# Two-layer transformer with gated linear attention, differential attention and convolutional feed-forward

A Trainium2 kernel in Tile, and a series of changes to it. Each change is traced through the code, then its result is given.

Each layer projects the tokens in `XH` and `XL` (high and low parts in F32R), runs gated linear attention and differential attention, applies the output projection, and ends with a convolutional feed-forward network. Outside `Blocks`, projection weights arrive in `RAW` by DMA and are split by `prep` into rotating slots of `WH` and `WL`, or into rows of `MH` and `ML` for slots 4 and up. Matmuls accumulate in eight PSUM banks; the first `NC` column pairs of the up-projection run as direct blocks, and the rest as seven-product block multiplications in `Blocks`. Normalisation and operand preparation are generators in `front`, `side` and `idle`, which `pump`, `need` and `drain` step between matmul blocks. The written order fixes which value each access sees, and generated semaphores enforce it between engines.

## The inputs

The reference program's inputs, by name, type and shape:

~~~text
x_prompt: float32 [1, 1024, 1024]
x_sample: float32 [1, 64, 1024]
cache_k: float32 [2, 1, 4, 256, 128]
cache_v: float32 [2, 1, 4, 256, 128]
state_gla: float32 [2, 1, 4, 64, 128]
state_conv: float32 [2, 1, 2, 5632]
t5_table: float32 [32, 4]
w_in: float32 [2, 1024, 3088]
w_gate_up: float32 [2, 16, 256]
b_gate_up: float32 [2, 256]
gla_norm: float32 [2, 128]
lam_params: float32 [2, 4, 64]
diff_norm: float32 [2, 128]
w_out: float32 [2, 1024, 1024]
ln_mix_pre: float32 [2, 1024]
ln_mix_post: float32 [2, 1024]
ln_ffn_pre: float32 [2, 1024]
ln_ffn_post: float32 [2, 1024]
w_ffn_up: float32 [2, 1024, 5632]
conv_w: float32 [2, 3, 5632]
conv_b: float32 [2, 5632]
w_ffn_down: float32 [2, 2816, 1024]
~~~

## The kernel

This version passes the check below. Parts that the changes do not touch are left out, as marked.

~~~python
import math
from collections import deque
from contextlib import ExitStack
import concourse.bass as bass
import concourse.tile as tile
from concourse import mybir
from concourse.masks import make_identity
from concourse._compat import with_exitstack
F32 = mybir.dt.float32
F32R = mybir.dt.float32r
U8 = mybir.dt.uint8
AF = mybir.ActivationFunctionType
ALU = mybir.AluOpType
AX = mybir.AxisListType
D = 1024
SEQ = 1024
DEC = 64
PAST = 256
T = SEQ + DEC
DEPTH = 2
FF = 2816
F2 = 2 * FF
NF = FF // 128
EPS = 1e-6
GROUPS = ((0, 384), (384, 384), (768, 320))
WSLOT = 1088
O_QG, O_KG, O_VG, O_RG, O_GD, O_QD, O_KD, O_VD = 0, 256, 512, 1024, 1536, 1552, 2064, 2576
NK = SEQ + PAST + DEC
BIG = 1.0e30
NC = 3
HT = T // 2
Q = HT // 2
NP = 7 * (NF - NC)
SKIPS = (0, 1, 2)
CHUNKS = ((0, 4), (4, 8), (8, 12), (12, 15), (15, 18))
def t5_bucket(rel):
    n = abs(rel)
    base = 16 if rel > 0 else 0
    if n < 8:
        return base + n
    edges = (8, 12, 16, 23, 32, 46, 64, 91)
    return base + 7 + sum(1 for e in edges if n >= e)
@with_exitstack
def hybrid_kernel(ctx: ExitStack, tc: tile.TileContext,
                  x_prompt, x_sample, cache_k, cache_v, state_gla, state_conv, t5_table,
                  w_in, w_gate_up, b_gate_up, gla_norm, lam_params, diff_norm, w_out,
                  ln_mix_pre, ln_mix_post, ln_ffn_pre, ln_ffn_post,
                  w_ffn_up, conv_w, conv_b, w_ffn_down,
                  y_prompt, y_sample, k_prompt, v_prompt, gla_prompt, conv_prompt,
                  k_sample, v_sample, gla_sample, conv_sample):
    nc = tc.nc
    sb = ctx.enter_context(tc.tile_pool(name="sb", bufs=1))
    pp = ctx.enter_context(tc.tile_pool(name="pp", bufs=1, space=bass.MemoryType.PSUM))
    dr = ctx.enter_context(tc.tile_pool(name="dr", bufs=1, space=bass.MemoryType.DRAM))
    ctx.enter_context(tc.manual_schedule())
    XH = sb.tile([128, 8, T], F32R, name="XH")
    XL = sb.tile([128, 8, T], F32R, name="XL")
    MH = sb.tile([128, 4, T], F32R, name="MH")
    ML = sb.tile([128, 4, T], F32R, name="ML")
    WH = sb.tile([128, 4 * WSLOT], F32R, name="WH")
    WL = sb.tile([128, 4 * WSLOT], F32R, name="WL")
    RAW = sb.tile([128, 2 * WSLOT], F32, name="RAW")
    ACC = sb.tile([128, 8 * T], F32, name="ACC")
    IDR = sb.tile([128, 128], F32R, name="IDR")
    IDN = sb.tile([128, 128], F32, name="IDN")
    RB = sb.tile([128, T], F32, name="RB")
    SQ = sb.tile([128, T], F32, name="SQ")
    TMP = sb.tile([128, 3088], F32, name="TMP")
    OGT = sb.tile([128, 768], F32, name="OGT")
    MSK = sb.tile([128, 2, 128], U8, name="MSK")
    VC = sb.tile([128, DEPTH, 300], F32, name="VC")
    CO = sb.tile([128, 2, 2, 44], F32, name="CO")
    HALO = sb.tile([128, 4, 2], F32, name="HALO")
    ONE = sb.tile([128, 1], F32, name="ONE")
    EPC = sb.tile([128, 1], F32, name="EPC")
    NEGH = sb.tile([128, 4], F32, name="NEGH")
    RS = sb.tile([128, 9], F32, name="RS")
    SML = sb.tile([128, 64], F32, name="SML")
    LAM = sb.tile([128, DEPTH], F32, name="LAM")
    PS = pp.tile([128, 8, 512], F32, name="PS")
    XS = dr.tile([128, 8, T], F32, name="XS")
    QSd = dr.tile([4, 2, 128, T], F32, name="QSd")
    KSd = dr.tile([4, 2, 128, NK], F32, name="KSd")
    VSd = dr.tile([T, 512], F32, name="VSd")
    BNR = dr.tile([4, 129 * 383], F32, name="BNR")
    BND = dr.tile([4, 128, 512], F32, name="BND")
    YD = dr.tile([NF, 128, T], F32, name="YD")
    accv = ACC.rearrange("p (k t) -> p k t", k=8)
    psf = PS.rearrange("p b n -> p (b n)")
    clock = {"pe": 0.0, "dve": 0.0}
    def mm(out, lhsT, rhs, **kw):
        n = 1
        for d in rhs.shape[1:]:
            n *= d
        clock["pe"] += max(0.107, n / 2400.0) if rhs.dtype == F32R else max(0.214, n / 600.0)
        nc.tensor.matmul(out, lhsT, rhs, **kw)
    def flip(out, in_, idn):
        clock["pe"] += 0.109
        nc.tensor.transpose(out, in_, idn)
    act = nc.scalar.activation
    class Vector:
        def __getattr__(self, name):
            op = getattr(nc.vector, name)
            def run(out, *a, **kw):
                n = 1
                for d in (a[0] if name == "tensor_reduce" else out).shape[1:]:
                    n *= d
                clock["dve"] = max(clock["dve"], clock["pe"] - 2.0) + 0.07 + n / 960.0
                return op(out, *a, **kw)
            return run
    V = Vector()
    def f(ap):
        return ap.bitcast(F32)
    pend = []
    side = deque()
    ring = {"banks": (0, 1, 2), "i": 0}
    def bank():
        b = ring["banks"][ring["i"] % len(ring["banks"])]
        ring["i"] += 1
        return b
# ... lines 121 to 127 left out
    def flush():
        while pend:
            pend.pop(0)()
        low_parts()
    front = deque()
    idle = deque()
    def step(q, i=0):
# ... lines 135 to 142 left out
        return v if wait else None
    def pump(n=1, ahead=1.5):
        while front and clock["pe"] >= front[0][1]:
            step(front)
        while n and side and clock["pe"] >= side[0][1] and clock["dve"] < clock["pe"] + ahead:
            step(side)
            n -= 1
        for i, e in enumerate(idle):
            if clock["pe"] >= e[1]:
                step(idle, i)
                break
        low_parts()
    def beside(gen, q=None):
        (side if q is None else q).append([gen, 0.0, None])
    def soon(gen, key, more=0.0):
        front.append([gen, max(clock["pe"] + 1.0, clock["dve"] + 0.5) + more, key])
    done = set()
    def push(key):
        for i, e in enumerate(front):
            if e[2] == key:
                step(front, i)
                break
    def need(key):
        while key not in done:
            for i, e in enumerate(front):
                if e[2] == key:
                    step(front, i)
                    break
            else:
                wait = step(side)
                if wait:
                    need(wait)
    def drain():
        while front or side or idle:
            step(front or side or idle)
    units = []
    st = {"dma": 0, "prep": 0, "t32": 0, "spill": 0}
    def add_unit(dma, slot):
        units.append((dma, slot))
        return len(units) - 1
    def fm_unit(w, c0, slot):
        return add_unit(lambda raw: nc.sync.dma_start(
            raw[:, :1024].rearrange("p (k c) -> p k c", k=8),
            w[:, c0:c0 + 128].rearrange("(k p) c -> p k c", p=128)), slot)
# ... lines 187 to 199 left out
    def down_unit(w, r0, slot):
        return add_unit(lambda raw: nc.sync.dma_start(raw[:, :1024], w[r0:r0 + 128, :]), slot)
    def part_unit(w, ja, jb, m, slot):
        n = jb - ja
        units.append((lambda raw: nc.sync.dma_start(
# ... lines 205 to 207 left out
    def fetch(n):
        while st["dma"] <= min(n, len(units) - 1):
            u = st["dma"]
            units[u][0](RAW[:, (u % 2) * WSLOT:(u % 2 + 1) * WSLOT])
            st["dma"] += 1
# ... lines 213 to 220 left out
    def wsl(hl, u, a, n):
        s = units[u][1]
        if any(x[0] == u for x in lows):
            low_parts()
        if s >= 4:
            return (MH, ML)[hl][:, s - 4, a:a + n]
        return (WH, WL)[hl][:, s * WSLOT + a:s * WSLOT + a + n]
    def width(u):
        return units[u][2] if len(units[u]) > 2 else 1024
    def prep(u, a, b):
        fetch(u)
        low_parts()
        src = RAW[:, (u % 2) * WSLOT + a:(u % 2) * WSLOT + b]
        hi, lo = wsl(0, u, a, b - a), wsl(1, u, a, b - a)
        act(hi, src, AF.Copy)
        lows.append((u, lo, src, f(hi), b == width(u)))
    def want(n):
        n = min(n, len(units) - 1)
        while st["prep"] <= n:
            u = st["prep"]
            prep(u, st.pop("part", 0), width(u))
            st["prep"] += 1
            if u + 1 not in held:
                fetch(u + 1)
    def want_part(b):
        prep(st["prep"], 0, b)
        st["part"] = b
    PASSES = ((0, 0), (0, 1), (1, 0))
    def fm_block(u, g, rhs, evict, passes=PASSES, cut=8):
        t0, n = GROUPS[g]
        b = bank()
        i = 0
        for ks in (range(cut), range(cut, 8)):
            for w, hl in passes:
                for k in ks:
                    mm(PS[:, b, :n], wsl(w, u, k * 128, 128), rhs(k, hl, t0, n),
                       start=i == 0, stop=i == 23)
                    i += 1
        defer(lambda: evict(b))
    def tt(t):
        return t * 128 if t < 8 else T - 128
# ... lines 262 to 271 left out
    def xrhs(k, hl, t0, n):
        return (XH, XL)[hl][:, k, t0:t0 + n]
# ... lines 274 to 298 left out
    def cw(l, i, u):
        c = i * 44 + u
        return VC[:, l, c:c + 1]
    def cb(l, u):
        return VC[:, l, 132 + u:133 + u]
    def ln(l, i, k):
        return VC[:, l, 264 + i * 8 + k:265 + i * 8 + k]
    lay = []
    sl = {"n": 0}
    def nxt(k=1):
        v = sl["n"] % 4
        sl["n"] += k
        return v
    for l in range(DEPTH):
        L = {}
        W = w_in[l]
        L["base"] = sl["n"] % 4
        def kq(h, slots):
            L["kd", h] = fm_unit(W, O_KD + h * 128, slots[0])
            L["qd", h] = fm_unit(W, O_QD + h * 128, slots[1])
        kq(0, (nxt(), nxt()))
        kq(1, (nxt(), nxt()))
        kq(2, (4, 5))
        L["vg0"] = slab_units(W, O_VG, nxt(2), extra=O_GD)
        L["rg0"] = slab_units(W, O_RG, nxt(2))
        L["kg0"] = fm_unit(W, O_KG, nxt())
        L["qg0"] = fm_unit(W, O_QG, nxt())
        L["vd0"] = slab_units(W, O_VD, nxt(2))
        L["vg1"] = slab_units(W, O_VG + 256, nxt(2))
        L["rg1"] = slab_units(W, O_RG + 256, nxt(2))
        L["kg1"] = fm_unit(W, O_KG + 128, nxt())
        L["qg1"] = fm_unit(W, O_QG + 128, nxt())
        L["vd1"] = slab_units(W, O_VD + 256, nxt(2))
        kq(3, (nxt(), nxt()))
        L["wo"] = [(m, fm_unit(w_out[l], m * 128, nxt())) for m in (0, 1, 2, 3, 4, 5, 6, 7, 0, 1, 2, 3, 4, 5, 6, 7)]
        for j in range(NC):
            L["up", j] = fm_unit(w_ffn_up[l], j * 128, nxt())
            fm_unit(w_ffn_up[l], FF + j * 128, nxt())
        L["prod"] = [nxt() for _ in range(NP)]
        for c, (ja, jb) in enumerate(CHUNKS):
            for m in range(8):
                L["dnc", c, m] = part_unit(w_ffn_down[l], ja, jb, m, nxt())
            nxt(c in SKIPS)
        held.update((L["dnc", 0, 0], L["dnc", 0, 1]))
        for j in range(18, NF):
            L["dn", j] = down_unit(w_ffn_down[l], j * 128, nxt())
        held.add(L["wo"][1][1])
        lay.append(L)
    def ssum(g, b):
        for j in range(3):
            t0 = tt(3 * g + j)
            mm(PS[:, b, j:j + 1], SQ[:, t0:t0 + 128], ONE, start=True, stop=True)
    def rstd(g, b, dst):
        act(dst, PS[:, b, 0:3], AF.Identity, scale=1.0 / D, bias=EPC)
        nc.gpsimd.tensor_tensor(dst, dst, NEGH[:, 0:3], ALU.pow)
    def bcast(g, b, src):
        for j in range(3):
# ... lines 356 to 358 left out
        if g < 2:
            act(RB[:, t0:t0 + n], PS[:, b, :n], AF.Copy)
        else:
            act(RB[:, t0:t0 + 256], PS[:, b, :256], AF.Copy)
            act(RB[:, SEQ:T], PS[:, b, 320:384], AF.Copy)
    def residual(g):
        t0, n = GROUPS[g]
        nc.sync.dma_start(f(XH[:, :, t0:t0 + n]), XS[:, :, t0:t0 + n])
    def acc_norm(g):
        c = SML[:, 3 * (g % 2):3 * (g % 2) + 3]
        ssum(g, 5)
        rstd(g, 5, c)
        yield 1.6
        bcast(g, 6, c)
        done.add(("acc", g))
        yield
    def chain(l, g, which, tag):
# ... lines 376 to 383 left out
        def a(k):
            return accv[:, k, t0:t0 + n]
# ... lines 386 to 397 left out
        if which == 1:
# ... lines 399 to 410 left out
            while (tag, "rs", g) not in done:
                yield tag, "rs", g
            def low(k):
                x = XH[:, k, t0:t0 + n]
                V.tensor_tensor(XL[:, k, t0:t0 + n], a(k), f(x), ALU.subtract)
# ... lines 416 to 454 left out
        def x_half(i, b):
            turn(f(XH), i, b)
            act(stages[i], PS[:, b], AF.Copy)
# ... lines 458 to 493 left out
    XST = ACC[:, 0:4096].rearrange("p (r c) -> p r c", r=4)
    XWT = ACC[:, 4096:6144].rearrange("p (r c) -> p r c", r=2)
    XTT = ACC[:, 6144:8192].rearrange("p (r c) -> p r c", r=2)
# ... lines 497 to 526 left out
    def spill_buf():
        st["spill"] += 1
        i = st["spill"] % 4
        return (MH, ML)[i % 2][:, 2 + i // 2]
# ... lines 531 to 554 left out
    def lam_cols():
        ORW = TMP[0:1, 2562:2690]
# ... lines 557 to 576 left out
    TB = sb.tile([128, 128], F32, name="TB")
# ... lines 578 to 585 left out
    E = [ACC[:, i * T:(i + 1) * T] for i in range(3)]
    GV = ACC[:, 3264:5568].rearrange("p (t c) -> p t c", t=9)
    GR = ACC[:, 5568:7872].rearrange("p (t c) -> p t c", t=9)
    SR = ACC[:, 7872:8384].rearrange("p (r c) -> p r c", r=4)
    KE = ACC[:, 8384:8640].rearrange("p (r c) -> p r c", r=2)
    GDT = SQ
    T32 = TMP[:, 0:768].rearrange("p (r c) -> p r c", r=2)
    KOUT = TMP[:, 768:1152]
    ASB = TMP[:, 1152:1664].rearrange("p (r h c) -> p r h c", r=2, h=2)
    VEV = TMP[:, 1664:2176].rearrange("p (r c) -> p r c", r=2)
    SPB = TMP[:, 1664:2432]
    OG = OGT.rearrange("p (r c) -> p r c", r=3)
    GDS = TMP[:, 3072:3088]
    WGU = TMP[0:16, 2720:2848]
    SST = TMP[:, 2720:2848]
    SQJ = TMP[:, 2848:2976]
    DECC = TMP[:, 2976:2993]
    GL = TMP[:, 2993:3010]
# ... lines 604 to 643 left out
        def bk(t, i):
            return 4 + 2 * (t % 2) + i
# ... lines 646 to 728 left out
        def ev(b):
            act(GV[:, t], PS[:, b, 0:256], AF.Copy, scale=RS[:, t:t + 1])
            if p == 0:
                act(GDS, PS[:, b, 256:272], AF.Copy, scale=RS[:, t:t + 1])
# ... lines 733 to 739 left out
        def ev(b):
            act(GR[:, t], PS[:, b, 0:256], AF.Copy, scale=RS[:, t:t + 1])
# ... lines 742 to 744 left out
        def ev(b):
            for i in (1, 2):
                e = E[i][:, t0:t0 + n]
                V.tensor_tensor(e, PS[:, b, :n], e, ALU.mult)
# ... lines 749 to 751 left out
        def ev(b):
            e = E[0][:, t0:t0 + n]
            V.scalar_tensor_tensor(e, PS[:, b, :n], 0.125, e, ALU.mult, ALU.mult)
# ... lines 755 to 766 left out
    def next_t32(n):
        st["t32"] += 1
        return T32[:, st["t32"] % 2, :n]
    def ev_qd(l, h, g):
        t0, n = GROUPS[g]
        def ev(b):
            x = next_t32(n)
            V.scalar_tensor_tensor(x, PS[:, b, :n], -0.125, RB[:, t0:t0 + n], ALU.mult, ALU.mult)
            split_out(x, n, [(0, n, QSd[h, :, :, t0:t0 + n])], h == 3)
# ... lines 776 to 778 left out
        def ev(b):
            x = next_t32(n)
            V.tensor_tensor(x, PS[:, b, :n], RB[:, t0:t0 + n], ALU.mult)
            cols = [(0, n, t0)] if g < 2 else [(0, 256, t0), (256, 64, SEQ + PAST)]
            split_out(x, n, [(a, w, KSd[h, :, :, c:c + w]) for a, w, c in cols], h == 3)
            def kout():
                b2 = bank()
                for j in range(3):
                    w = 64 if 3 * g + j == 8 else 128
                    flip(PS[:w, b2, j * 128:(j + 1) * 128], x[:, j * 128:j * 128 + w], IDN)
                if g < 2:
                    act(KOUT, PS[:, b2, 0:384], AF.Copy)
                    nc.scalar.dma_start(k_prompt[l, 0, h, t0:t0 + 384].rearrange("(a p) c -> p a c", p=128),
                                      KOUT.rearrange("p (a c) -> p a c", a=3))
                else:
                    act(KOUT[:, 0:256], PS[:, b2, 0:256], AF.Copy)
                    act(KOUT[0:64, 256:384], PS[0:64, b2, 256:384], AF.Copy)
                    nc.gpsimd.dma_start(k_prompt[l, 0, h, t0:t0 + 256].rearrange("(a p) c -> p a c", p=128),
                                      KOUT[:, 0:256].rearrange("p (a c) -> p a c", a=2))
                    nc.gpsimd.dma_start(k_sample[l, 0, h], KOUT[0:64, 256:384])
            later.append(kout)
# ... lines 800 to 806 left out
    def cache_prep(l):
        c = TMP[:, 1664:2176].rearrange("p (h a c) -> p h a c", h=2, a=2)
        def load(h):
            nc.sync.dma_start(c[:, h % 2], cache_k[l, 0, h].rearrange("(a p) c -> p a c", p=128))
        load(0)
# ... lines 812 to 821 left out
        def ev(b):
            x = VEV[:, t % 2]
            act(x, PS[:, b, 0:256], AF.Copy, scale=RS[:, t:t + 1])
            x3 = x.rearrange("p (h c) -> p h c", h=2)
            if t < 8:
                nc.sync.dma_start(v_prompt[l, 0, 2 * s:2 * s + 2, t * 128:(t + 1) * 128].rearrange("h t c -> t h c"), x3)
                nc.sync.dma_start(VSd[t * 128:(t + 1) * 128, s * 256:(s + 1) * 256], x)
            else:
                nc.sync.dma_start(v_sample[l, 0, 2 * s:2 * s + 2].rearrange("h t c -> t h c"), x3[64:])
                nc.sync.dma_start(VSd[SEQ:T, s * 256:(s + 1) * 256], x[64:])
# ... lines 832 to 852 left out
    def kcols(k, k0, n):
        return k[0][:, k0:k0 + n] if k0 < SEQ else k[1][:, k0 - SEQ:k0 - SEQ + n]
    VB = ACC[:, 0:2816].rearrange("p (r t c) -> p r t c", r=2, t=11)
    P0 = ACC[:, 2816:5888].rearrange("p (r c) -> p r c", r=3)
    P1 = ACC[:, 5888:7936].rearrange("p (r c) -> p r c", r=2)
    AT = TMP[:, 0:2048].rearrange("p (r c) -> p r c", r=2)
    OD = TMP[:, 2048:2560].rearrange("p (r c) -> p r c", r=4)
    OSQ = TMP[:, 2560:2688]
# ... lines 861 to 883 left out
    C_STEPS = (0, 1, 1, 1, 1)
    PERMS = ((8, 2, 3, 4, 6, 5, 7, 1, 0),) * 3 + ((2, 1, 0, 4, 6, 5, 7, 3, 8),)
    WANTS = (27, 27)
    def phase_b(l, wo, head_hook, after=lambda: None):
        items = [(h, i) for h in range(4) for i in PERMS[h]]
        half = []
        for h, i in items:
            small_k = i < 4 or i == 8
            half.append(sum(1 for x in half if x is not None) % 2 ^ 1 if small_k else None)
        def geom(j):
            h, i = items[j]
            if i == 8:
                return 64, 320, SEQ, 0, [(0, SEQ, 128, None), (128, SEQ + 128, 192, 0)]
            K = (i + 1) * 128
            w = min(256, K)
            far = K - w
            n0 = far if far <= 256 else min(512, far - (256 if far > 512 else 0))
            base = 512 - n0 if far > 256 else 0
            pieces = [(base, 0, n0, None)] if far else []
            if far > n0:
                pieces.append((512, n0, far - n0, None))
            pieces.append((base + far, far, w, 256 - w))
            return 128, K, i * 128, base, pieces
        def sview(j, m):
            rows, K, q0, base, pieces = geom(j)
            o = m * 1024 + base + 512 * (half[j] or 0)
            return psf[:rows, o:o + K]
        def S(j, m):
            h, i = items[j]
            rows, K, q0, base, pieces = geom(j)
            q, kh, kl, bn = stacks(l, h)
            lq = q[m][:, q0:q0 + rows]
# ... lines 916 to 923 left out
        def small(j, a, n=1):
            o = 16 + (j % 6) * 8 + a
            return SML[:geom(j)[0], o:o + n]
        def MIN(j, m):
            V.tensor_reduce(small(j, m), sview(j, m), AX.X, ALU.min)
        def EXP(j, m):
            rows, K = geom(j)[:2]
            dst = (P0[:rows, j % 3, :K], P1[:rows, j % 2, :K])[m]
            act(dst, sview(j, m), AF.Exp, bias=small(j, m), scale=-1.0, accum_out=small(j, 2 + m))
        def C1(j):
            V.reciprocal(small(j, 4, 2), small(j, 2, 2))
        def C2(j):
            V.tensor_scalar(small(j, 6), small(j, 2), small(j, 5), LAM[:geom(j)[0], l:l + 1], ALU.mult, ALU.mult)
# ... lines 937 to 966 left out
        def O1(j):
            rows = geom(j)[0]
            act(OD[:rows, j % 4], PS[:rows, 6 + j % 2, 0:128], AF.Copy, scale=small(j, 4))
        def O2(j):
            rows = geom(j)[0]
            act(OSQ[:rows], OD[:rows, j % 4], AF.Square, accum_out=small(j, 7))
# ... lines 973 to 979 left out
        def OT(j):
            rows = geom(j)[0]
            flip(PS[:, 6 + j % 2, 128:128 + rows], OD[:rows, j % 4], IDN[:rows, :rows])
        def oh(j):
            rows, K, q0 = geom(j)[:3]
            return (items[j][0], slice(q0, q0 + rows), PS[:, 6 + j % 2, 128:128 + rows], VC[:, l, 299:300])
        def OHH(j):
            h, q, src, dn = oh(j)
            act(XL[:, h, q], src, AF.Copy, scale=dn)
# ... lines 989 to 991 left out
        N = len(items)
# ... lines 993 to 1010 left out
    EX = TMP[:, 0:772].rearrange("p (r c) -> p r c", r=2)
# ... lines 1012 to 1019 left out
    def sq_add(src, g, first):
        t0, n = GROUPS[g]
        sq = SQ[:, t0:t0 + n]
        if first:
            act(sq, src, AF.Square)
# ... lines 1025 to 1031 left out
    def ev_wo(m, g, first, last):
        t0, n = GROUPS[g]
        def ev(b):
            act(accv[:, m, t0:t0 + n], PS[:, b, :n], AF.Copy)
            sq_add(PS[:, b, :n], g, first)
            if last:
                sq_flush()
        return ev
    CV = TMP[:, 772:2316].rearrange("p (r c) -> p r c", r=4)
    fl = {"q": [], "n": 0}
    def ffn_step(l, new):
        q = fl["q"]
        q.insert(0, new)
        mid = q[1] if len(q) > 1 else None
        del q[3:]
        tail = []
        if new is not None:
            b, j, s, g = new["b"], new["j"], new["s"], new["g"]
            t0, n = GROUPS[g]
            u = j + s * NF
            fl["n"] += 1
            e = EX[:, fl["n"] % 2]
            hal = HALO[:, 2 * (j % 2) + s]
            if g == 0:
                V.memset(e[:, 0:2], 0.0)
            else:
                V.tensor_copy(e[:, 0:2], hal)
            if g < 2:
                act(e[:, 2:2 + n], PS[:, b, :n], AF.Copy)
                tail.append((hal, e[:, n:n + 2]))
                w = n
            else:
                V.tensor_copy(e[:, 258:260], VC[:, l, 176 + u:176 + u + 45:44])
                act(e[:, 2:258], PS[:, b, :256], AF.Copy)
                act(e[:, 260:324], PS[:, b, 256:320], AF.Copy)
                tail.append((CO[:, 0, :, u], e[:, 256:258]))
                tail.append((CO[:, 1, :, u], e[:, 322:324]))
                w = 322
            c = CV[:, fl["n"] % 4, 0:w]
            act(c, e[:, 0:w], AF.Identity, bias=cb(l, u), scale=cw(l, 0, u))
            new.update(e=e, c=c, w=w, u=u, t0=t0, n=n)
        if mid is not None:
            e, c, w, u = mid["e"], mid["c"], mid["w"], mid["u"]
            V.scalar_tensor_tensor(c, e[:, 1:1 + w], cw(l, 1, u), c, ALU.mult, ALU.add)
        for a in tail:
            V.tensor_copy(*a)
        if mid is not None:
            V.scalar_tensor_tensor(c, e[:, 2:2 + w], cw(l, 2, u), c, ALU.mult, ALU.add)
            if mid["s"] == 0:
                act(c, c, AF.Gelu_apprx_tanh)
            else:
                y, n, g = q[2]["c"], mid["n"], mid["g"]
                if g < 2:
                    V.tensor_tensor(y[:, :n], y[:, :n], c, ALU.mult)
                else:
                    V.tensor_tensor(y[:, :256], y[:, :256], c[:, :256], ALU.mult)
                    V.tensor_tensor(y[:, 256:320], y[:, 258:322], c[:, 258:322], ALU.mult)
                nc.gpsimd.dma_start(YD[mid["j"], :, mid["t0"]:mid["t0"] + n], y[:, :n])
    def fresh(l):
        for k in range(4):
            b11, b12 = accv[:, k, :HT], accv[:, k, HT:]
            b21, b22 = accv[:, k + 4, :HT], accv[:, k + 4, HT:]
            V.tensor_tensor(b11, b12, b11, ALU.subtract)
            act(MH[:, k, :HT], b11, AF.Copy)
            yield
            V.tensor_tensor(b12, b22, b12, ALU.subtract)
            V.tensor_tensor(b22, b22, b11, ALU.subtract)
            act(MH[:, k, HT:], b22, AF.Copy)
            yield
            V.tensor_tensor(ML[:, k, :HT], b11, f(MH[:, k, :HT]), ALU.subtract)
            V.tensor_tensor(b21, b21, b22, ALU.subtract)
            yield
            V.tensor_tensor(ML[:, k, HT:], b22, f(MH[:, k, HT:]), ALU.subtract)
            yield
        done.add(("fresh", l))
        yield
    T3 = WH.rearrange("p (a k t) -> p a k t", a=2, k=4)
    def late_split(i):
        k = i % 4
        if i < 4:
            src, hi, lo = accv[:, k, HT:], T3[:, 0, k], T3[:, 1, k]
        else:
            src, hi, lo = accv[:, k + 4, :HT], XH[:, k, HT:], XL[:, k, HT:]
        act(hi, src, AF.Copy)
        return lambda: V.tensor_tensor(lo, src, f(hi), ALU.subtract)
    SG = [accv[:, 0:4, i * 128:(i + 1) * 128] for i in range(4)]
    EB = (ACC[:, 4340:5432], ACC[:, 5432:6524])
    CB = (ACC[:, 6524:7614], ACC[:, 7614:8704])
    P1S, U4S, U2S = OGT[:, 0:HT], TMP[:, 2316:2316 + HT], TMP[:, 0:HT]
    def two(ap):
        return ap.rearrange("p (s t) -> p s t", s=2)
    class Blocks:
        def __init__(self, l):
            self.l = l
            self.n = NF - NC
            self.slots = lay[l]["prod"]
            self.lows = {}
        def start(self):
            self.off = ring["banks"][(ring["i"] - 1) % 6] // 2 + 1
        def bank(self, p):
            return (p + self.off) % 4 * 2
        def raw(self, n):
            if n % 2 == 0:
                return RB[:, :1024], SQ[:, :1024]
            return RAW[:, :1024], RAW[:, WSLOT:WSLOT + 1024]
        def load(self, n):
            if n < self.n:
                for s, r in enumerate(self.raw(n)):
                    c0 = s * FF + (NC + n) * 128
                    nc.sync.dma_start(r.rearrange("p (k c) -> p k c", k=8),
                                      w_ffn_up[self.l][:, c0:c0 + 128].rearrange("(k p) c -> p k c", p=128))
        def part(self, p):
            s = self.slots[p] * WSLOT
            return [WL[:, s + i * 512:s + i * 512 + 512] for i in range(2)]
        def prep(self, p):
            n, i = divmod(p, 7)
            if n >= self.n:
                return
            a, b = [r.rearrange("p (k c) -> p k c", k=8) for r in self.raw(n)]
            a11, a12, a21, a22 = a[:, :4], a[:, 4:], b[:, :4], b[:, 4:]
            s1, s2, s4, s3 = SG
            src = (a11, s2, s1, s4, s3, a12, a22)[i]
            if i == 1:
                V.tensor_tensor(s1, a21, a22, ALU.add)
                V.tensor_tensor(s2, s1, a11, ALU.subtract)
            if i == 3:
                V.tensor_tensor(s4, a12, s2, ALU.subtract)
            if i == 4:
                V.tensor_tensor(s3, a11, a21, ALU.subtract)
            hi, lo = [x.rearrange("p (k c) -> p k c", k=4) for x in self.part(p)]
            act(hi, src, AF.Copy)
            self.lows[p] = (lo, src, f(hi))
        def low(self, p):
            if p in self.lows:
                V.tensor_tensor(*self.lows.pop(p), ALU.subtract)
        def rhs(self, i, k, hl, s):
            X, M = (XH, XL)[hl], (MH, ML)[hl]
            c = slice(s * Q, s * Q + Q)
            d = slice(HT + s * Q, HT + s * Q + Q)
            return (X[:, k, c], M[:, k, d], M[:, k, c], X[:, k + 4, d], T3[:, hl, k, c], X[:, k + 4, c], X[:, k, d])[i]
        def mms(self, p):
# ... lines 1173 to 1201 left out
        def evict(self, p):
            if p < 0:
                return
            n, i = divmod(p, 7)
            b = self.bank(p)
            out = PS[:, b:b + 2, :Q]
            if i == 0:
                act(two(P1S), out, AF.Copy)
            elif i == 1:
                V.tensor_tensor(two(U2S), out, two(P1S), ALU.add)
            elif i == 2:
                V.tensor_tensor(two(U4S), out, two(U2S), ALU.add)
            elif i == 3:
                self.second(0, b, U4S)
            elif i == 4:
                self.second(1, b, U4S)
                V.tensor_tensor(two(U2S), out, two(U2S), ALU.add)
            else:
                s = i - 5
                V.tensor_tensor(two(EB[s][:, 2:2 + HT]), out, two((P1S, U2S)[s]), ALU.add)
                self.ends(s, n)
        def conv(self, p):
            n, i = divmod(p, 7)
            if i == 6 and n < self.n:
                self.tap(0, 0, n)
            n -= 1
            if n < 0 or i > 4:
                return
            if i == 0:
                self.tap(1, 0, n)
                self.tap(0, 1, n)
            elif i == 1:
                self.tap(0, 2, n)
            elif i == 2:
                act(CB[0], CB[0], AF.Gelu_apprx_tanh)
                self.tap(1, 1, n)
            elif i == 3:
                self.tap(1, 2, n)
            else:
                y, c = CB
                V.tensor_tensor(y[:, :SEQ], y[:, :SEQ], c[:, :SEQ], ALU.mult)
                V.tensor_tensor(y[:, SEQ:T], y[:, SEQ + 2:T + 2], c[:, SEQ + 2:T + 2], ALU.mult)
                nc.gpsimd.dma_start(YD[NC + n], y[:, :T])
    def y_home(j):
        c = next((i for i, (ja, jb) in enumerate(CHUNKS) if ja <= j < jb), 5)
        r = j - (CHUNKS + ((18, NF),))[c][0]
        return ((MH, ML, r), (XH, XL, r), (XH, XL, 4 + r), (MH, ML, r), (XH, XL, r), (MH, ML, r))[c]
    def y_load(j, dst):
        nc.sync.dma_start(dst, YD[j])
    def y_high(j, src):
        h, _, r = y_home(j)
        act(h[:, r], src, AF.Copy)
    def y_low(j, src):
        h, lo, r = y_home(j)
        V.tensor_tensor(lo[:, r], src, f(h[:, r]), ALU.subtract)
    def ev_dn(first, last, m, g):
        t0, n = GROUPS[g]
        def ev(b):
            a = accv[:, m, t0:t0 + n]
            if first:
                act(a, PS[:, b, :n], AF.Copy)
            else:
                V.tensor_tensor(a, PS[:, b, :n], a, ALU.add)
            if last:
                sq_add(a, g, m == 0)
                if m == 7:
                    sq_flush()
                if l + 1 == DEPTH:
                    act(a, a, AF.Copy, scale=ln(l, 3, m))
        return ev
    def part_mms(b, c, m, g):
        t0, n = GROUPS[g]
        ja, jb = CHUNKS[c]
        u = L["dnc", c, m]
        i = 0
        for j in range(ja, jb):
            h, lo, r = y_home(j)
            for w, hl in PASSES:
                mm(PS[:, b, :n], wsl(w, u, (j - ja) * 128, 128), (h, lo)[hl][:, r, t0:t0 + n],
                   start=i == 0, stop=i == 3 * (jb - ja) - 1)
                i += 1
    def dn_mms(b, fs, m, g, first, last):
        t0, n = GROUPS[g]
        tot = len(fs) * 3
        i = 0
        for jj in fs:
            for w, hl in ((0, 0), (0, 1), (1, 0)):
                mm(PS[:, b, :n], wsl(w, L["dn", jj], m * 128, 128), (MH, ML)[hl][:, jj - 18, t0:t0 + n],
                   start=first and i == 0, stop=last and i == tot - 1)
                i += 1
    def conv_out(l):
        yield 6.0
        for i in range(4):
            flip(PS[0:44, 6, i * 128:(i + 1) * 128], CO[:, i // 2, i % 2], IDN)
        o = TMP[0:44, 772:1284]
        V.tensor_copy(o, PS[0:44, 6])
        for s, dst in ((0, conv_prompt), (1, conv_sample)):
            nc.sync.dma_start(dst[l, 0].rearrange("r (a p) -> a r p", p=128),
                              o[:, s * 256:s * 256 + 256].rearrange("a (r p) -> a r p", r=2))
        yield
    V.memset(RS, 1.0)
    starts = [start_tile(t) for t in range(9)]
    nc.scalar.dma_start(SQ[0:8, 384:512], ln_mix_pre[0].rearrange("(a p) -> a p", p=128))
    def ln_first():
        flip(PS[:, 3, :8], SQ[0:8, 384:512], IDN[:8, :8])
        V.tensor_copy(VC[:, 0, 264:272], PS[:, 3, :8])
    def vec_first():
        vec_loads(0)
        nc.sync.dma_start(TB, t5_table.rearrange("b h -> (b h)").partition_broadcast(128))
    START = "l12f013fw2110w223b05w4bw0bbww4363vb5b5744b65668b7bV7b7b88b8bsb"
# ... lines 1312 to 1317 left out
    for l in range(DEPTH):
        L = lay[l]
# ... lines 1320 to 1325 left out
            def ev(b):
                if l:
                    need((tag, "rs", g))
                elif h == 0 and kind == "kd":
                    bcast(g, 3, RS[:, 3 * g:3 * g + 3])
                e(b)
# ... lines 1332 to 1401 left out
        def vd_block(s, t):
            tm_block(L["vd%d" % s], t, 256, ev_vd(l, s, t))
# ... lines 1404 to 1445 left out
        for kind in ("kd", "qd"):
            for g in range(3):
                if kind == "qd" and g == 2:
                    drain()
                kq_block(kind, 3, g)
                if kind == "qd" and g == 0:
                    load_k(l, 0, ((0, 1), (1, 0)), (0,))
                if kind == "qd" and g == 1:
                    need(("gla", l, 1, 10))
                    load_v(l, 0)
                pump()
        load_k(l, 0, ((1, 0), (1, 1)), (1,))
        load_k(l, 0, ((1, 1),), (0,))
# ... lines 1459 to 1472 left out
        plan += [(2, i, i + 3 if i > 8 else 0) for i in range(8, 12)]
        plan += [(2, i, i + 3 if i > 12 else 15) for i in range(12, 16)]
        def c_blocks():
            ring["banks"] = (0, 1, 2, 3, 4, 7)
            for g in range(3):
                residual(g)
            for n, (g, i, w) in enumerate(plan):
                m, u = L["wo"][i]
                if w:
                    want(wo[0] + w)
                fm_block(u, g, wo_rhs, ev_wo(m, g, n % 8 == 0, n % 8 == 7))
                yield
                pump()
                if n % 8 == 7:
                    flush()
                    soon(acc_norm(g), ("acc", g))
                    beside(chain(l, g, 1, tag))
        tag = ("C", l)
        blocks = c_blocks()
        steps = iter(C_STEPS)
        def c_start():
            for _ in range(next(steps, 0)):
                next(blocks)
        phase_b(l, wo, hook, c_start)
        for _ in blocks:
            pass
        def up_block(j, s, g):
            need((tag, "x", g))
            fm_block(L["up", j] + s, g, xrhs, lambda b: ffn_step(l, {"b": b, "j": j, "s": s, "g": g}))
        for g in range(3):
            for j in range(2):
                for s in range(2):
                    up_block(j, s, g)
                    if g == 0 and j == 0:
                        want(L["up", 1] + s)
                    if g == 2 and s + 2 * j in (1, 2):
                        want(L["up", 1] + 1 + s + 2 * j)
                    if (g, j, s) == (2, 0, 0):
                        beside(fresh(l))
                    pump(2)
        blk = Blocks(l)
        for j in range(2, NC):
            for g in range(3):
                for s in range(2):
                    up_block(j, s, g)
                    if j + 1 < NC:
                        if g == 0:
                            want(L["up", j] + 2 + s)
                    elif (g, s) == (0, 0):
                        blk.load(0)
                    elif (g, s) == (1, 1):
                        blk.prep(0)
                    elif (g, s) == (2, 0):
                        need(("fresh", l))
                        drain()
                        blk.low(0)
                        blk.prep(1)
                    pump(2)
        blk.low(1)
        blk.start()
        for p in range(NP):
            n, i = divmod(p, 7)
            blk.mms(p)
            if p == 0:
                flush()
                blk.load(1)
                blk.prep(2)
                blk.low(2)
            elif p < 3:
                ffn_step(l, None)
            if p == 4:
                for e in EB:
                    V.memset(e[:, 0:2], 0.0)
            blk.evict(p - 1)
            blk.prep(p + 3)
            blk.conv(p)
            if p < 4:
                lows2 = [late_split(2 * p), late_split(2 * p + 1)]
                for x in lows2:
                    x()
            blk.low(p + 3)
            if i == 4:
                blk.load(n + 2)
            if n == blk.n - 1:
                d0 = L["dnc", 0, 0]
                ys = TMP[:, 544:544 + T]
                if i == 0:
                    y_load(0, ys)
                elif i == 3:
                    y_high(0, ys)
                    y_low(0, ys)
                    y_load(3, ys)
                elif i == 4:
                    y_load(1, RB)
                    y_load(2, SQ)
                    held.difference_update((d0, d0 + 1))
                    fetch(d0 + 1)
                elif i == 5:
                    want(d0)
                    y_high(1, RB)
                    y_low(1, RB)
                elif i == 6:
                    want(d0 + 1)
                    y_high(2, SQ)
                    y_low(2, SQ)
                    y_high(3, ys)
                    y_low(3, ys)
        ring["i"] = (2, 4, 0, 0)[blk.bank(NP - 1) // 2]
        left = [lambda: (blk.evict(NP - 1), blk.conv(NP))]
        left += [lambda p=p: blk.conv(p) for p in range(NP + 1, NP + 5)]
        for c, (ja, jb) in enumerate(CHUNKS):
            nx = range(*CHUNKS[c + 1]) if c + 1 < len(CHUNKS) else range(18, NF)
            for m in range(8):
                for g in range(3):
                    b = bank()
                    part_mms(b, c, m, g)
                    if left:
                        left.pop(0)()
                    defer(lambda m=m, g=g, b=b, c=c: ev_dn(c == 0, False, m, g)(b))
                    if g == 0:
                        want(L["dnc", c, m] + 2)
                    for i, j in enumerate(nx):
                        buf = (RB, SQ)[i % 2]
                        at = (m, g) == (i + 2 if i < 2 else i + 3, 0), (m, g) == (i + 2 if i < 2 else i + 3, 1)
                        if at[0]:
                            y_high(j, buf)
                        if at[1]:
                            y_low(j, buf)
                            if i < 2 and i + 2 < len(nx):
                                y_load(nx[i + 2], buf)
                        if i < 2 and (m, g) == (0, 2):
                            y_load(j, buf)
        for g in range(3):
            residual(g)
        n = L["dn", 18]
        flush()
        want(n + 3)
        beside(conv_out(l), idle)
        for g in range(3):
            ahead = range(6) if g == 0 else ()
            bs = {m: bank() for m in ahead}
            for m in ahead:
                dn_mms(bs[m], (18, 19), m, g, True, False)
                pump()
            for m in range(8):
                if m in bs:
# ... lines 1619 to 1640 left out
_INS = ['x_prompt', 'x_sample', 'cache_k', 'cache_v', 'state_gla', 'state_conv', 't5_table', 'w_in', 'w_gate_up', 'b_gate_up', 'gla_norm', 'lam_params', 'diff_norm', 'w_out', 'ln_mix_pre', 'ln_mix_post', 'ln_ffn_pre', 'ln_ffn_post', 'w_ffn_up', 'conv_w', 'conv_b', 'w_ffn_down']
_OUTS = [((1, 1024, 1024), 'float32'), ((1, 64, 1024), 'float32'),
# ... lines 1643 to 1646 left out
def kernel(**inputs):
# ... lines 1648 to 1654 left out
    for name in _INS:
        a = _np.ascontiguousarray(inputs[name])
        arrays[f"in_{name}_dram"] = a
        args.append(nc.dram_tensor(f"in_{name}_dram", a.shape, _mybir.dt.from_np(a.dtype), kind="ExternalInput").ap())
    for i, (shape, dtype) in enumerate(_OUTS):
        dt = _mybir.dt.from_np(_np.dtype(dtype))
        args.append(nc.dram_tensor(f"out_{i}_dram", shape, dt, kind="ExternalOutput").ap())
# ... lines 1662 to 1666 left out
~~~

## The check

Each version is built for the chip and then run in the instruction-level simulator with its race detector on. The run must end, and the outputs must be finite and agree with the reference within bounds. A version can fail by a data race (a PSUM bank conflict among them), a semaphore race, a deadlock, NaN or inf, wrong values, a read of memory that it has not written, or a refusal by the build. The simulator fills memory that was never written with NaN and refuses most reads of bytes that still belong to an earlier tile. Tile gives a tile its slot at its first write; tiles of one tag take their slots in the order in which the code first writes them, while other ready work may be reordered; a deadlock over slots is found when the kernel is built.

## Change 1, to the kernel above

~~~diff
--- before.py
+++ after.py
@@ -70,7 +70,7 @@
     MSK = sb.tile([128, 2, 128], U8, name="MSK")
     VC = sb.tile([128, DEPTH, 300], F32, name="VC")
     CO = sb.tile([128, 2, 2, 44], F32, name="CO")
-    HALO = sb.tile([128, 4, 2], F32, name="HALO")
+    HALO = sb.tile([128, 8, 2], F32, name="HALO")
     ONE = sb.tile([128, 1], F32, name="ONE")
     EPC = sb.tile([128, 1], F32, name="EPC")
     NEGH = sb.tile([128, 4], F32, name="NEGH")
@@ -1482,7 +1482,7 @@
                     want(wo[0] + w)
                 fm_block(u, g, wo_rhs, ev_wo(m, g, n % 8 == 0, n % 8 == 7))
                 yield
-                pump()
+                pump(3)
                 if n % 8 == 7:
                     flush()
                     soon(acc_norm(g), ("acc", g))
~~~

The change doubles the middle dimension of HALO from four to eight and lets `pump` in `c_blocks` run up to three side steps per block instead of one. Two things are to be checked: whether the larger HALO still fits in SBUF beside the other tiles, and whether every `chain` step that `pump(3)` brings forward still follows the writes and reads of `accv`, RB, XH and XL that it depends on.

`HALO` goes from 32 to 64 bytes a partition. Rounded up to 32 bytes each, the printed `sb` tiles came to 212,288 bytes: `XH`, `XL` and `ACC` take 34,816 each, `MH`, `ML`, `WH` and `WL` 17,408 each. The Trainium skill's page on SBUF gives about 208 KiB usable, 212,992 bytes. The new sum of 212,320 fits, and `2 * (j % 2) + s` still addresses entries 0 to 3.

`beside(chain(l, g, 1, tag))` stands after a group's eighth block and after `flush()`. All evictions into that group's `accv` columns, and all its reads through `rhs(k, hl, t0, n)`, are issued by then; `residual` ran for all groups before the first block.

Later blocks belong to other groups, whose columns (0–383, 384–767, 768–1087) are disjoint in `accv`, `RB`, `XH` and `XL`. Blocks use banks 0–4 and 7, `acc_norm` 5 and 6. `pump(3)` changes only a count: `step(side)` keeps each generator's order, readiness is a key in `done`, and `need` already steps `side` without any limit.

Verdict: it passes the check.

Result: the version passed the check.

## Change 2, to the kernel above

This one passes the check and is taken as given; later changes start from it.

~~~diff
--- before.py
+++ after.py
@@ -1131,7 +1131,7 @@
         def bank(self, p):
             return (p + self.off) % 4 * 2
         def raw(self, n):
-            if n % 2 == 0:
+            if (self.n - n) % 2:
                 return RB[:, :1024], SQ[:, :1024]
             return RAW[:, :1024], RAW[:, WSLOT:WSLOT + 1024]
         def load(self, n):
@@ -1246,14 +1246,19 @@
         c = next((i for i, (ja, jb) in enumerate(CHUNKS) if ja <= j < jb), 5)
         r = j - (CHUNKS + ((18, NF),))[c][0]
         return ((MH, ML, r), (XH, XL, r), (XH, XL, 4 + r), (MH, ML, r), (XH, XL, r), (MH, ML, r))[c]
+    def like(ap, src):
+        return two(ap) if len(src.shape) > 2 else ap
     def y_load(j, dst):
-        nc.sync.dma_start(dst, YD[j])
+        nc.sync.dma_start(dst, like(YD[j], dst))
     def y_high(j, src):
         h, _, r = y_home(j)
-        act(h[:, r], src, AF.Copy)
+        act(like(h[:, r], src), src, AF.Copy)
     def y_low(j, src):
         h, lo, r = y_home(j)
-        V.tensor_tensor(lo[:, r], src, f(h[:, r]), ALU.subtract)
+        V.tensor_tensor(like(lo[:, r], src), src, f(like(h[:, r], src)), ALU.subtract)
+    def y_both(j, src):
+        y_high(j, src)
+        y_low(j, src)
     def ev_dn(first, last, m, g):
         t0, n = GROUPS[g]
         def ev(b):
~~~

## Change 3, on top of change 2

~~~diff
--- before.py
+++ after.py
@@ -332,8 +332,9 @@
         kq(3, (nxt(), nxt()))
         L["wo"] = [(m, fm_unit(w_out[l], m * 128, nxt())) for m in (0, 1, 2, 3, 4, 5, 6, 7, 0, 1, 2, 3, 4, 5, 6, 7)]
         for j in range(NC):
-            L["up", j] = fm_unit(w_ffn_up[l], j * 128, nxt())
-            fm_unit(w_ffn_up[l], FF + j * 128, nxt())
+            a, b = (6, 7) if j == 2 else (nxt(), nxt())
+            L["up", j] = fm_unit(w_ffn_up[l], j * 128, a)
+            fm_unit(w_ffn_up[l], FF + j * 128, b)
         L["prod"] = [nxt() for _ in range(NP)]
         for c, (ja, jb) in enumerate(CHUNKS):
             for m in range(8):
@@ -1131,7 +1132,7 @@
         def bank(self, p):
             return (p + self.off) % 4 * 2
         def raw(self, n):
-            if (self.n - n) % 2:
+            if n % 2 == 0:
                 return RB[:, :1024], SQ[:, :1024]
             return RAW[:, :1024], RAW[:, WSLOT:WSLOT + 1024]
         def load(self, n):
~~~

The change places the two up-projection units of `j == 2` in slots 6 and 7, outside the `nxt()` rotation, and makes `Blocks.raw` choose by the parity of `n`. Two things are to be checked: whether `MH` and `ML` rows 2 and 3 hold those weights until their last `up_block` despite `fresh`, and whether the shifted slots of `L["prod"]` and `L["dnc"]` overwrite only consumed data.

Slots 6 and 7 resolve to `(MH, ML)[hl][:, s - 4, a:a + n]`, so `L["up", 2]` lies in row 2 and `L["up", 2] + 1` in row 3, columns 0 to 1023. Both are prepared in group 2 by `want(L["up", 1] + 1 + s + 2 * j)`, after blocks (j, s) = (0, 1) and (1, 0). `beside(fresh(l))` is queued after block (0, 0); two `pump(2)` calls before the second `want` allow it four steps, which cover k = 0 only. So `fresh` reaches rows 2 and 3 after the weights are there.

The six blocks of `j == 2` come next. After `up_block(2, 0, 2)` stands `need(("fresh", l))`, which returns only when k = 3 is finished: `act(MH[:, k, :HT], b11, AF.Copy)` and `act(MH[:, k, HT:], b22, AF.Copy)` have replaced all of row 3. `up_block(2, 1, 2)` then takes activations for weights, and tokens 768 to 1087 get a wrong product.

`L["prod"]` now starts on the slots of `L["up", 0]`, consumed in the first loop, and `L["dnc"]` still follows it in rotation; the shift overwrites nothing live.

Verdict: it gives wrong values.

Result: the version gave wrong values.

~~~text
output 0 (1, 1024, 1024): relative error 6.559e-01 (under 2e-2 is asked for); farthest at (0, 866, 477): -17.47907829284668 for 13.259666442871094
output 1 (1, 64, 1024): relative error 1.313e+00 (under 2e-2 is asked for); farthest at (0, 40, 156): -7.533110618591309 for 19.983591079711914
output 2 (2, 1, 4, 1024, 128): relative error 4.348e-01 (under 2e-2 is asked for); farthest at (1, 0, 1, 948, 89): -2.5107789039611816 for 2.9892523288726807
output 3 (2, 1, 4, 1024, 128): relative error 4.371e-01 (under 2e-2 is asked for); farthest at (1, 0, 2, 934, 88): 2.6217899322509766 for -3.1098053455352783
output 4 (2, 1, 4, 64, 128): relative error 1.105e+00 (under 2e-2 is asked for); farthest at (1, 0, 1, 1, 113): -23.240345001220703 for 0.4380468726158142
[cut]
~~~

## Change 4, on top of change 2

~~~diff
--- before.py
+++ after.py
@@ -27,11 +27,11 @@
 O_QG, O_KG, O_VG, O_RG, O_GD, O_QD, O_KD, O_VD = 0, 256, 512, 1024, 1536, 1552, 2064, 2576
 NK = SEQ + PAST + DEC
 BIG = 1.0e30
-NC = 3
+NC = 4
 HT = T // 2
 Q = HT // 2
 NP = 7 * (NF - NC)
-SKIPS = (0, 1, 2)
+SKIPS = (0, 1)
 CHUNKS = ((0, 4), (4, 8), (8, 12), (12, 15), (15, 18))
 def t5_bucket(rel):
     n = abs(rel)
@@ -70,7 +70,7 @@
     MSK = sb.tile([128, 2, 128], U8, name="MSK")
     VC = sb.tile([128, DEPTH, 300], F32, name="VC")
     CO = sb.tile([128, 2, 2, 44], F32, name="CO")
-    HALO = sb.tile([128, 4, 2], F32, name="HALO")
+    HALO = sb.tile([128, 8, 2], F32, name="HALO")
     ONE = sb.tile([128, 1], F32, name="ONE")
     EPC = sb.tile([128, 1], F32, name="EPC")
     NEGH = sb.tile([128, 4], F32, name="NEGH")
@@ -332,8 +332,9 @@
         kq(3, (nxt(), nxt()))
         L["wo"] = [(m, fm_unit(w_out[l], m * 128, nxt())) for m in (0, 1, 2, 3, 4, 5, 6, 7, 0, 1, 2, 3, 4, 5, 6, 7)]
         for j in range(NC):
-            L["up", j] = fm_unit(w_ffn_up[l], j * 128, nxt())
-            fm_unit(w_ffn_up[l], FF + j * 128, nxt())
+            a, b = (6, 7) if j == 2 else (nxt(), nxt())
+            L["up", j] = fm_unit(w_ffn_up[l], j * 128, a)
+            fm_unit(w_ffn_up[l], FF + j * 128, b)
         L["prod"] = [nxt() for _ in range(NP)]
         for c, (ja, jb) in enumerate(CHUNKS):
             for m in range(8):
@@ -895,7 +896,7 @@
             if i == 8:
                 return 64, 320, SEQ, 0, [(0, SEQ, 128, None), (128, SEQ + 128, 192, 0)]
             K = (i + 1) * 128
-            w = min(256, K)
+            w = K if K <= 256 else 224
             far = K - w
             n0 = far if far <= 256 else min(512, far - (256 if far > 512 else 0))
             base = 512 - n0 if far > 256 else 0
@@ -1051,7 +1052,7 @@
             u = j + s * NF
             fl["n"] += 1
             e = EX[:, fl["n"] % 2]
-            hal = HALO[:, 2 * (j % 2) + s]
+            hal = HALO[:, 2 * (j % 4) + s]
             if g == 0:
                 V.memset(e[:, 0:2], 0.0)
             else:
@@ -1279,7 +1280,7 @@
         ja, jb = CHUNKS[c]
         u = L["dnc", c, m]
         i = 0
-        for j in range(ja, jb):
+        for j in (0, 2, 1, 3) if c == 0 else range(ja, jb):
             h, lo, r = y_home(j)
             for w, hl in PASSES:
                 mm(PS[:, b, :n], wsl(w, u, (j - ja) * 128, 128), (h, lo)[hl][:, r, t0:t0 + n],
@@ -1487,7 +1488,7 @@
                     want(wo[0] + w)
                 fm_block(u, g, wo_rhs, ev_wo(m, g, n % 8 == 0, n % 8 == 7))
                 yield
-                pump()
+                pump(3)
                 if n % 8 == 7:
                     flush()
                     soon(acc_norm(g), ("acc", g))
@@ -1504,35 +1505,32 @@
         def up_block(j, s, g):
             need((tag, "x", g))
             fm_block(L["up", j] + s, g, xrhs, lambda b: ffn_step(l, {"b": b, "j": j, "s": s, "g": g}))
+        u0 = L["up", 0]
         for g in range(3):
-            for j in range(2):
+            for i, j in enumerate((0, 1, 2) if g < 2 else (2, 0, 1)):
                 for s in range(2):
                     up_block(j, s, g)
-                    if g == 0 and j == 0:
-                        want(L["up", 1] + s)
-                    if g == 2 and s + 2 * j in (1, 2):
-                        want(L["up", 1] + 1 + s + 2 * j)
-                    if (g, j, s) == (2, 0, 0):
+                    if g == 0 and i < 2:
+                        want(u0 + 2 * i + 2 + s)
+                    if g == 2 and i == 1:
+                        want(u0 + 6 + s)
+                    if (g, i, s) == (2, 0, 0):
                         beside(fresh(l))
-                    pump(2)
+                    pump(3)
         blk = Blocks(l)
-        for j in range(2, NC):
-            for g in range(3):
-                for s in range(2):
-                    up_block(j, s, g)
-                    if j + 1 < NC:
-                        if g == 0:
-                            want(L["up", j] + 2 + s)
-                    elif (g, s) == (0, 0):
-                        blk.load(0)
-                    elif (g, s) == (1, 1):
-                        blk.prep(0)
-                    elif (g, s) == (2, 0):
-                        need(("fresh", l))
-                        drain()
-                        blk.low(0)
-                        blk.prep(1)
-                    pump(2)
+        for g in range(3):
+            for s in range(2):
+                up_block(3, s, g)
+                if (g, s) == (0, 0):
+                    blk.load(0)
+                elif (g, s) == (1, 1):
+                    blk.prep(0)
+                elif (g, s) == (2, 0):
+                    need(("fresh", l))
+                    drain()
+                    blk.low(0)
+                    blk.prep(1)
+                pump(3)
         blk.low(1)
         blk.start()
         for p in range(NP):
@@ -1560,28 +1558,24 @@
                 blk.load(n + 2)
             if n == blk.n - 1:
                 d0 = L["dnc", 0, 0]
-                ys = TMP[:, 544:544 + T]
+                ys = (TMP[:, HT:HT + T], two(RB), accv[:, 0:2, HT:], two(SQ))
                 if i == 0:
-                    y_load(0, ys)
-                elif i == 3:
-                    y_high(0, ys)
-                    y_low(0, ys)
-                    y_load(3, ys)
-                elif i == 4:
-                    y_load(1, RB)
-                    y_load(2, SQ)
                     held.difference_update((d0, d0 + 1))
                     fetch(d0 + 1)
+                    for j in (0, 2):
+                        y_load(j, ys[j])
+                elif i == 3:
+                    y_both(0, ys[0])
+                elif i == 4:
+                    y_load(1, ys[1])
+                    y_load(3, ys[3])
+                    y_both(2, ys[2])
                 elif i == 5:
                     want(d0)
-                    y_high(1, RB)
-                    y_low(1, RB)
+                    y_both(1, ys[1])
                 elif i == 6:
                     want(d0 + 1)
-                    y_high(2, SQ)
-                    y_low(2, SQ)
-                    y_high(3, ys)
-                    y_low(3, ys)
+                    y_both(3, ys[3])
         ring["i"] = (2, 4, 0, 0)[blk.bank(NP - 1) // 2]
         left = [lambda: (blk.evict(NP - 1), blk.conv(NP))]
         left += [lambda p=p: blk.conv(p) for p in range(NP + 1, NP + 5)]
~~~

The change raises NC to 4, interleaves three up-projection columns per group, rearranges the last block's `y_load` staging, narrows the biased piece in `geom` to 224 columns and uses `pump(3)`. Two things are to be checked: whether `geom` and `half` keep every `sview` inside its own PSUM banks for each K, and whether `MH` and `ML` rows 2 and 3 keep the `j == 2` weights until `fresh` may overwrite them.

For i = 3, K is 512, `w` is 224 and `far` is 288. The test `far <= 256` fails, so `n0` is 288 and `base` is 512 - 288 = 224, with pieces at 224 and 512. An item with `i < 4` is meant to fit the one 512-column bank that `half` selects. In head 0, item 2 has i = 3 and `half` 1. Its `sview` starts at m * 1024 + 224 + 512: columns 736–1247 for m = 0 and 1760–2271 for m = 1.

The biased piece for m = 0 thus occupies 1024–1247 in bank 2, where item 1 (i = 2, `half` 0) has its m = 1 scores at 1024–1407. For m = 1 it occupies 2048–2271 in bank 4, outside the four score banks. Scores and another item's data share columns. What `O1` scales into `OD`, at `TMP[:, 2048:2560]`, is no longer a mean of values; an entry of the size of `BIG = 1.0e30` leaves fp32 when `O2` squares it.

Rows 2 and 3 of `MH` and `ML` are safe: between `up_block(2, 0, 2)` and `up_block(2, 1, 2)`, `pump(3)` allows three steps of `fresh`, all on k = 0.

Verdict: it produces NaN or inf.

Result: the version produced NaN or inf.

~~~text
NonfiniteError: dt.float32@TMP_77_set+2048:[[3088, 128], [1, 128]]_acted has 8192 nonfinite elements, 50%
~~~

## Change 5, on top of change 2

~~~diff
--- before.py
+++ after.py
@@ -27,11 +27,11 @@
 O_QG, O_KG, O_VG, O_RG, O_GD, O_QD, O_KD, O_VD = 0, 256, 512, 1024, 1536, 1552, 2064, 2576
 NK = SEQ + PAST + DEC
 BIG = 1.0e30
-NC = 3
+NC = 4
 HT = T // 2
 Q = HT // 2
 NP = 7 * (NF - NC)
-SKIPS = (0, 1, 2)
+SKIPS = (0, 1)
 CHUNKS = ((0, 4), (4, 8), (8, 12), (12, 15), (15, 18))
 def t5_bucket(rel):
     n = abs(rel)
@@ -70,7 +70,7 @@
     MSK = sb.tile([128, 2, 128], U8, name="MSK")
     VC = sb.tile([128, DEPTH, 300], F32, name="VC")
     CO = sb.tile([128, 2, 2, 44], F32, name="CO")
-    HALO = sb.tile([128, 4, 2], F32, name="HALO")
+    HALO = sb.tile([128, 8, 2], F32, name="HALO")
     ONE = sb.tile([128, 1], F32, name="ONE")
     EPC = sb.tile([128, 1], F32, name="EPC")
     NEGH = sb.tile([128, 4], F32, name="NEGH")
@@ -332,8 +332,9 @@
         kq(3, (nxt(), nxt()))
         L["wo"] = [(m, fm_unit(w_out[l], m * 128, nxt())) for m in (0, 1, 2, 3, 4, 5, 6, 7, 0, 1, 2, 3, 4, 5, 6, 7)]
         for j in range(NC):
-            L["up", j] = fm_unit(w_ffn_up[l], j * 128, nxt())
-            fm_unit(w_ffn_up[l], FF + j * 128, nxt())
+            a, b = (6, 7) if j == 2 else (nxt(), nxt())
+            L["up", j] = fm_unit(w_ffn_up[l], j * 128, a)
+            fm_unit(w_ffn_up[l], FF + j * 128, b)
         L["prod"] = [nxt() for _ in range(NP)]
         for c, (ja, jb) in enumerate(CHUNKS):
             for m in range(8):
@@ -895,10 +896,10 @@
             if i == 8:
                 return 64, 320, SEQ, 0, [(0, SEQ, 128, None), (128, SEQ + 128, 192, 0)]
             K = (i + 1) * 128
-            w = min(256, K)
+            w = K if K <= 256 else 224
             far = K - w
-            n0 = far if far <= 256 else min(512, far - (256 if far > 512 else 0))
-            base = 512 - n0 if far > 256 else 0
+            n0 = far if far <= 288 else min(512, far - (256 if far > 512 else 0))
+            base = 512 - n0 if far > 288 else 0
             pieces = [(base, 0, n0, None)] if far else []
             if far > n0:
                 pieces.append((512, n0, far - n0, None))
@@ -1051,7 +1052,7 @@
             u = j + s * NF
             fl["n"] += 1
             e = EX[:, fl["n"] % 2]
-            hal = HALO[:, 2 * (j % 2) + s]
+            hal = HALO[:, 2 * (j % 4) + s]
             if g == 0:
                 V.memset(e[:, 0:2], 0.0)
             else:
@@ -1279,7 +1280,7 @@
         ja, jb = CHUNKS[c]
         u = L["dnc", c, m]
         i = 0
-        for j in range(ja, jb):
+        for j in (0, 2, 1, 3) if c == 0 else range(ja, jb):
             h, lo, r = y_home(j)
             for w, hl in PASSES:
                 mm(PS[:, b, :n], wsl(w, u, (j - ja) * 128, 128), (h, lo)[hl][:, r, t0:t0 + n],
@@ -1504,35 +1505,32 @@
         def up_block(j, s, g):
             need((tag, "x", g))
             fm_block(L["up", j] + s, g, xrhs, lambda b: ffn_step(l, {"b": b, "j": j, "s": s, "g": g}))
+        u0 = L["up", 0]
         for g in range(3):
-            for j in range(2):
+            for i, j in enumerate((0, 1, 2) if g < 2 else (2, 0, 1)):
                 for s in range(2):
                     up_block(j, s, g)
-                    if g == 0 and j == 0:
-                        want(L["up", 1] + s)
-                    if g == 2 and s + 2 * j in (1, 2):
-                        want(L["up", 1] + 1 + s + 2 * j)
-                    if (g, j, s) == (2, 0, 0):
+                    if g == 0 and i < 2:
+                        want(u0 + 2 * i + 2 + s)
+                    if g == 2 and i == 1:
+                        want(u0 + 6 + s)
+                    if (g, i, s) == (2, 0, 0):
                         beside(fresh(l))
-                    pump(2)
+                    pump(3)
         blk = Blocks(l)
-        for j in range(2, NC):
-            for g in range(3):
-                for s in range(2):
-                    up_block(j, s, g)
-                    if j + 1 < NC:
-                        if g == 0:
-                            want(L["up", j] + 2 + s)
-                    elif (g, s) == (0, 0):
-                        blk.load(0)
-                    elif (g, s) == (1, 1):
-                        blk.prep(0)
-                    elif (g, s) == (2, 0):
-                        need(("fresh", l))
-                        drain()
-                        blk.low(0)
-                        blk.prep(1)
-                    pump(2)
+        for g in range(3):
+            for s in range(2):
+                up_block(3, s, g)
+                if (g, s) == (0, 0):
+                    blk.load(0)
+                elif (g, s) == (1, 1):
+                    blk.prep(0)
+                elif (g, s) == (2, 0):
+                    need(("fresh", l))
+                    drain()
+                    blk.low(0)
+                    blk.prep(1)
+                pump(3)
         blk.low(1)
         blk.start()
         for p in range(NP):
@@ -1560,28 +1558,24 @@
                 blk.load(n + 2)
             if n == blk.n - 1:
                 d0 = L["dnc", 0, 0]
-                ys = TMP[:, 544:544 + T]
+                ys = (TMP[:, HT:HT + T], two(RB), accv[:, 0:2, HT:], two(SQ))
                 if i == 0:
-                    y_load(0, ys)
-                elif i == 3:
-                    y_high(0, ys)
-                    y_low(0, ys)
-                    y_load(3, ys)
-                elif i == 4:
-                    y_load(1, RB)
-                    y_load(2, SQ)
                     held.difference_update((d0, d0 + 1))
                     fetch(d0 + 1)
+                    for j in (0, 2):
+                        y_load(j, ys[j])
+                elif i == 3:
+                    y_both(0, ys[0])
+                elif i == 4:
+                    y_load(1, ys[1])
+                    y_load(3, ys[3])
+                    y_both(2, ys[2])
                 elif i == 5:
                     want(d0)
-                    y_high(1, RB)
-                    y_low(1, RB)
+                    y_both(1, ys[1])
                 elif i == 6:
                     want(d0 + 1)
-                    y_high(2, SQ)
-                    y_low(2, SQ)
-                    y_high(3, ys)
-                    y_low(3, ys)
+                    y_both(3, ys[3])
         ring["i"] = (2, 4, 0, 0)[blk.bank(NP - 1) // 2]
         left = [lambda: (blk.evict(NP - 1), blk.conv(NP))]
         left += [lambda p=p: blk.conv(p) for p in range(NP + 1, NP + 5)]
~~~

The change raises NC to 4, interleaves three up-projection columns per group, rearranges the last block's `y_load` staging, and gives `geom` a 224-column biased piece with 288 as threshold. Two things are to be checked: whether every `geom` piece stays in one PSUM bank with the right bias columns, and whether `MH` and `ML` rows 2 and 3 keep the `j == 2` weights until `fresh` may overwrite them.

For K = 384, `far` is 160 and the pieces fill columns 0–383. For K = 512, `far` is 288, so `base` is 0 and the pieces are 0–287 and 288–511: exactly one bank, under either `half`. K = 640 gives 96–511 and 512–735; K = 768 and 896 start at 224 and 96 and both end at 991; K = 1024 gives 0–511, 512–799 and 800–1023. No piece crosses column 512 or leaves its pair of banks. The biased piece reads from bias column 256 - 224 = 32. Keys outside it lie at least 97 positions back, and `t5_bucket` puts every distance from 91 up in one bucket, so they need no separate bias.

Slots 6 and 7 are rows 2 and 3 of `MH` and `ML`. Group 2 runs `j == 2` first; `fresh` is queued after `up_block(2, 0, 2)`, and one `pump(3)` precedes `up_block(2, 1, 2)`. Three steps of `fresh` write row 0 only, since each k takes four, so row 2 is first touched at step nine. The weights' last read is already issued. `HALO[:, 2 * (j % 4) + s]` gives the four columns eight separate entries. In the staging, block 16 is finished with `RAW` at p = 115, before `fetch(d0 + 1)` at p = 119, and block 17 with `RB` and `SQ` at p = 122, before `y_load` fills them at p = 123.

Verdict: it passes the check.

Result: the version passed the check.

## Change 6, on top of change 2

~~~diff
--- before.py
+++ after.py
@@ -1131,7 +1131,7 @@
         def bank(self, p):
             return (p + self.off) % 4 * 2
         def raw(self, n):
-            if (self.n - n) % 2:
+            if n % 2 == 0:
                 return RB[:, :1024], SQ[:, :1024]
             return RAW[:, :1024], RAW[:, WSLOT:WSLOT + 1024]
         def load(self, n):
@@ -1487,7 +1487,7 @@
                     want(wo[0] + w)
                 fm_block(u, g, wo_rhs, ev_wo(m, g, n % 8 == 0, n % 8 == 7))
                 yield
-                pump()
+                pump(3)
                 if n % 8 == 7:
                     flush()
                     soon(acc_norm(g), ("acc", g))
~~~

The change makes `Blocks.raw` choose its buffers by the parity of `n` instead of `self.n - n`, and lets `pump` in `c_blocks` run up to three side steps per block. Two things are to be checked: whether `raw(n)` leaves RAW, RB and SQ free when `fetch` and `y_load` fill them in the last block, and whether `chain` steps taken earlier still respect `acc_norm` and the reads by `wo_rhs`.

`self.n` is 22 - 3 = 19, and for n from 0 to 18 `n % 2 == 0` holds exactly where `(self.n - n) % 2` is 1. Block 17 uses `RAW` and the last, 18, uses `RB` and `SQ`. `blk.prep(p + 3)` and `blk.low(p + 3)` finish block 17's last piece, 125, at p = 122; `fetch(d0 + 1)` comes at p = 130 (i = 4). `load(18)` runs at p = 116, after block 16's last piece at p = 115. Block 18's last piece, 132, is finished at p = 129, and `y_load(1, RB)` and `y_load(2, SQ)` follow at p = 130. All three buffers are free when refilled.

`c_blocks` queues a chain only at `n % 8 == 7`, after `flush()` and `soon(acc_norm(g), ("acc", g))`. Its group's reads by `wo_rhs`, made with that group's `t0, n`, are all issued by then, and later blocks read and write other columns.

Against `acc_norm` the order is a flag, `done.add(("acc", g))`, with `front` stepped first in `pump`. The count never carried it: `need` steps `side` without a limit and resolves each key it yields.

Verdict: it passes the check.

Result: the version passed the check.
